# A change to a kernel

A Trainium2 kernel in Tile. Each change is traced through the code before it is run; then its result is given, and at the end why.

## The inputs

From the reference program:

~~~python
D_MODEL = 1024
BATCH = 1
SEQ = 512
DEPTH = 1
N_MEM = 256
EPS = 1e-6
GLA_HEADS = 4
GLA_DK = D_MODEL // 16
GLA_DV = D_MODEL // 8
GLA_RANK = 16
GLA_GATE_NORMALIZER = 16.0
GLA_CHUNK = 64
MOBA_HEADS = 4
MOBA_DH = D_MODEL // 16
MOBA_BLOCK = 256
MOBA_TOPK = 3
MOBA_QBLOCK = 128
MEM_HEADS = 4
MEM_DH = D_MODEL // 16
GLA_QK_W = GLA_HEADS * GLA_DK
GLA_V_W = GLA_HEADS * GLA_DV
MOBA_W = MOBA_HEADS * MOBA_DH
MEM_W = MEM_HEADS * MEM_DH
D_MIX = GLA_V_W + MOBA_W + MEM_W
IN_SPLITS = (GLA_QK_W, GLA_QK_W, GLA_V_W, GLA_V_W, GLA_RANK, MOBA_W, MOBA_W, MOBA_W, MEM_W)
D_IN = sum(IN_SPLITS)
N_GROUPS = 4
EXPERTS_PER_GROUP = 8
N_EXPERTS = N_GROUPS * EXPERTS_PER_GROUP
MOE_TOPK = 2
MOE_FF = D_MODEL // 2
MOE_BLOCK = 128
LRU_WIDTH = D_MODEL
LRU_BLOCKS = 16
LRU_BLOCK_W = LRU_WIDTH // LRU_BLOCKS
LRU_C = 8.0
CONV_W = 4
ATT_HEADS = 16
ATT_HEAD_DIM = 64
ATT_WIDTH = ATT_HEADS * ATT_HEAD_DIM
Q_BLOCK = 128
D_FF = 4 * D_MODEL
PLE_DIM = 256
NORM_EPS = 1e-6
def setup_inputs(seed=0):
    out = dict(first_inputs(seed))
    for name, value in second_inputs(seed + 1).items():
        if name != "x":
            out[name + "_2"] = value
    return out
def setup_inputs(seed=0):
    import zlib
    import numpy as np
    out = dict(_drawn_inputs(seed))
    spreads = {}
    factors = {'mem_norm_g': 8.0,
     'gla_out_norm_g': 9.52,
     'moba_q_norm_g': 8.0,
     'moba_k_norm_g': 8.0,
     'mem_q_norm_g': 8.0,
     'mem_k_norm_g': 8.0,
     'b_router_group': 25.015,
     'b_router_expert': 4.367,
     'norm_mix_g_2': 5.909,
     'b_rgate_2': 25.37,
     'b_igate_2': 21.732,
     'norm_mlp_g_2': 12.289,
     'norm_ple_g_2': 200.0,
     'norm_final_g_2': 22.829,
     'ffn_norm_g': 3.431,
     'conv_b_2': 3.933,
     'w_ple_gate_2': 21.968,
     'p_2': 8.0,
     'w_ple_2': 8.0}
    for name, (base, spread) in spreads.items():
        noise = np.random.default_rng([zlib.crc32(name.encode()), seed]).standard_normal(out[name].shape)
        drawn = base * np.exp(spread * noise) if base else spread * noise
        out[name] = jnp.asarray(drawn.astype(out[name].dtype))
    for name, factor in factors.items():
        out[name] = (out[name] * factor).astype(out[name].dtype)
    return out
~~~

## The kernel

This version passes the check below. Parts that the changes do not touch are left out, as marked.

~~~python
from contextlib import ExitStack
from itertools import chain
import concourse.bass as bass
import concourse.tile as tile
from concourse import mybir
from concourse.masks import make_identity
F32 = mybir.dt.float32
F32R = mybir.dt.float32r
BF16 = mybir.dt.bfloat16
U32 = mybir.dt.uint32
I32 = mybir.dt.int32
AF = mybir.ActivationFunctionType
ALU = mybir.AluOpType
AX = mybir.AxisListType
PSUM = bass.MemoryType.PSUM
P = 128
S = 512
D = 1024
NT = S // P
KD = D // P
# ... lines 21 to 24 left out
SLOTS = 64
FF = 512
# ... lines 27 to 32 left out
def _program(tc, nc, es, I, out):
    cp = es.enter_context(tc.tile_pool(name="cp", bufs=1))
    wp = es.enter_context(tc.tile_pool(name="wp", bufs=2))
    ap_ = es.enter_context(tc.tile_pool(name="ap_", bufs=20))
    cnt = [0]
    def nm(s):
        cnt[0] += 1
        return f"{s}_{cnt[0]}"
# ... lines 41 to 48 left out
    def a4(shape, dt=F32):
        return ap_.tile(shape, dt, tag="a", name=nm("a"))
    def bank(t, shape):
        return banks[t][0].tile(list(shape), F32, tag=t, name=nm(t))
    def mm(shape=(P, 512)):
        return bank("mm", shape)
    def sc(shape=(P, 512)):
        return bank("sc", shape)
    def pvb(shape=(P, 512)):
        return bank("pv", shape)
    def tr(shape=(P, 4, P)):
        return bank("tr" if "tr" in banks else "pv", shape)
    def b32(ap):
        return ap.bitcast(F32)
    psum(mm=3, sc=2, tr=2, pv=1)
# ... lines 64 to 71 left out
    def load_gains(names, r0):
        raw = a4([P, P])
        nc.vector.memset(raw, 0.0)
        r = 0
        for name, n in names:
            src = I[name][0]
            if n == 1:
                for j in range(2):
                    nc.sync.dma_start(raw[r:r + 1, 64 * j:64 * j + 64], src.unsqueeze(0))
# ... lines 81 to 83 left out
            if name == "conv_w_2":
                src = src.rearrange("k (c p) -> (k c) p", p=P)
            else:
                src = src.rearrange("(c p) -> c p", p=P)
            nc.sync.dma_start(raw[r:r + n, :], src)
# ... lines 89 to 102 left out
    def rstd_of(pool, ss, dim, eps=EPS):
        n = ss.shape[1]
# ... lines 105 to 109 left out
    def split(hi, lo, src, scale=1.0):
        i = nc.scalar.activation(hi, src, AF.Identity, scale=scale)
        if isinstance(scale, float) and scale == 1.0:
            nc.vector.tensor_tensor(lo, src, b32(hi), op=ALU.subtract)
        else:
            nc.vector.scalar_tensor_tensor(lo, src, scale, b32(hi), op0=ALU.mult, op1=ALU.subtract)
        return i
# ... lines 117 to 123 left out
    def mmul(ps, lhs, rhs, start, stop, more=False):
        i = nc.tensor.matmul(ps, lhs, rhs, start=start, stop=stop, skip_group_check=more).ins
        key = ps.tensor.name
        if start and key in last_of:
            tc.add_manual_dep(i, last_of[key], no_sync, reason="bank order")
        if stop:
            last_of[key] = i.name
        chained(i)
# ... lines 132 to 148 left out
    def mm3(ps, lh, ll, rh, rl, first, last, more=False):
        mmul(ps, lh, rh, first, False, more)
        mmul(ps, lh, rl, False, False, more)
        mmul(ps, ll, rh, False, last, more)
    def load_w(src):
        parts = src if isinstance(src, list) else [src]
        kk = parts[0].shape[0] // P
        n = sum(s_.shape[1] for s_ in parts)
        w = wp.tile([P, kk, n], F32, tag="w", name=nm("w"))
        n0 = 0
        for s_ in parts:
            n1 = n0 + s_.shape[1]
# ... lines 161 to 163 left out
    class Halves:
        def __init__(self, shape):
            self.t = [a4([P, 4, shape[2]], F32R) for _ in range(2)]
# ... lines 167 to 169 left out
    class Stream:
        def __init__(self, pool, srcs, n_half=0):
            self.pool, self.srcs, self.i, self.n_half = pool, srcs, 0, n_half
            self.raw, self.hl, self.todo, self.pool_too, self.own = [], [], [], (), {}
# ... lines 174 to 176 left out
        def ahead(self, n, parts=1):
            self.tick(99)
            while len(self.hl) <= min(n, len(self.srcs) - 1):
                self.load(len(self.hl))
                w = self.raw[len(self.hl)]
                if len(self.hl) < self.n_half:
                    wh, wl = Halves(w.shape), Halves(w.shape)
                elif len(self.hl) in self.own:
                    wh, wl = self.own[len(self.hl)]
                else:
                    wh = self.pool.tile(list(w.shape), F32R, tag="wh", name=nm("wh"))
                    wl = self.pool.tile(list(w.shape), F32R, tag="wl", name=nm("wl"))
# ... lines 189 to 194 left out
                n_k = w.shape[1] // parts
# ... lines 196 to 213 left out
    def evac(dst, src, scale=None):
        ev[0] += 1
        if ev[0] % 2:
            if scale is None:
                nc.vector.tensor_copy(dst, src)
            else:
                nc.vector.tensor_scalar(dst, src, scale, None, op0=ALU.mult)
        else:
            if scale is None:
                nc.scalar.activation(dst, src, AF.Copy)
            else:
                nc.scalar.activation(dst, src, AF.Identity, scale=scale)
    V = nc.vector
    hpool_cm = tc.tile_pool(name="hp1", bufs=2, side="right")
# ... lines 228 to 233 left out
    def t8(shape, dt=F32):
        return t1.tile(list(shape), dt, tag="t8", name=nm("t8"), bufs=6)
    def t2(shape, dt=F32):
        return t1.tile(list(shape), dt, tag="t2", name=nm("t2"), bufs=8)
# ... lines 238 to 240 left out
    def load_rows(src, n, c0=0):
        ts = []
        for c in range(c0, n):
            t = a4([P, D])
            nc.sync.dma_start(t, src[c * P:(c + 1) * P, :])
# ... lines 246 to 252 left out
    st = Stream(hp, [w_in[:, c:c + 256] for c in (0, 256, 512, 768, 1552, 1808, 2064, 1024, 1280, 2320)]
                + [w_kv[:, 0:256], w_kv[:, 256:512]]
                + [w_out[:, c:c + 256] for c in range(0, D, 256)] + [I["w_ple_2"][0]])
# ... lines 256 to 277 left out
    eight = [mm() for _ in range(3)] + [sc() for _ in range(2)] + [tr((P, S)) for _ in range(2)] + [pvb()]
    hT = [a4([P, 2, S], F32R) for _ in range(KD)]
    WK = 2
    ss0 = t1.tile([P, NT], F32, name="ss0")
    for c in range(NT):
# ... lines 283 to 287 left out
        if c % 2:
            cs = slice((c - 1) * P, (c + 1) * P)
            for k in range(KD):
                q0 = k % 2 * 256
                i_ = split(hT[k][:, 0, cs], hT[k][:, 1, cs], eight[c // 2 * 4 + k // 2][:, q0:q0 + 256],
                           scale=gc("attn_norm_g", k))
                if (c, k) == (1, WK):
                    lr_after = i_
        if c == 1:
            i_ = split(w_lrh, w_lrl, w_lr)
# ... lines 298 to 300 left out
    junk0 = t8([P, D])
# ... lines 302 to 305 left out
    rt0 = rstd_of(t1, ss0, D)
    rsq0 = t1.tile([P, NT], F32, name="rsq0")
    V.tensor_tensor(rsq0, rt0, rt0, op=ALU.mult)
# ... lines 309 to 315 left out
    for m in range(2):
        q = a4([P, 2, S])
# ... lines 318 to 332 left out
    for m in range(2):
        sa = a4([P, 8, P])
# ... lines 335 to 341 left out
    def run(steps):
        for _ in steps:
            pass
    def fm1(consume):
        wh, wl = st.get(4)
        for m in range(2):
            ps = mm()
            for k in range(KD):
                mm3(ps, wh[:, k, m * P:(m + 1) * P], wl[:, k, m * P:(m + 1) * P],
                    hT[k][:, 0, :], hT[k][:, 1, :], k == 0, k == KD - 1)
# ... lines 352 to 355 left out
    def tm1(nch, consume, cc_hl):
        wh, wl = st.get(4)
        for c2 in range(nch // 2):
            ps = mm((P, 2, 256))
# ... lines 360 to 368 left out
    def h_hl(k, c):
        return hT[k][:, 0, c * P:(c + 1) * P], hT[k][:, 1, c * P:(c + 1) * P]
    lr_ps = mm()
    def lr(k):
        mm3(lr_ps[0:16, :], w_lrh[:, k, :], w_lrl[:, k, :], hT[k][:, 0, :], hT[k][:, 1, :], k == 0, k == KD - 1)
    expT, kinT, kenT = (a4([P, 2, S]) for _ in range(3))
# ... lines 375 to 383 left out
    def decay(m):
        gps_ = sc()
        mmul(gps_, w_gk[:, m * P:(m + 1) * P], lrT, start=True, stop=True)
# ... lines 387 to 389 left out
        act(ab, ab, AF.Exp, scale=-1.0)
        act(ab, ab, AF.Ln, bias=1.0)
        V.tensor_scalar(g16, gps_, bcol, 0.0, op0=ALU.add, op1=ALU.min)
        V.tensor_tensor(g16, g16, ab, op=ALU.subtract)
# ... lines 394 to 396 left out
        act(ec, cuf, AF.Exp, scale=1.0 / 16.0)
        act(g16, cuf, AF.Exp, scale=-1.0 / 16.0)
# ... lines 399 to 401 left out
        act(ke, ke, AF.Exp, scale=1.0 / 16.0)
# ... lines 403 to 409 left out
    for i, _ in enumerate(chain(fm1(lambda m, ps: q_ps.append(ps)), fm1(got_k))):
        if LR + i < KD:
            lr(LR + i)
        if i == RB[0]:
            rp = sc()
            mmul(rp, ones, dg.rearrange("p c t -> p (c t)"), True, True)
# ... lines 416 to 427 left out
    V.tensor_tensor(w_r, w_r, gffn.broadcast_to([P, KD, 36]), op=ALU.mult)
    w_rh = rp_.tile([P, KD, 36], F32R, name="w_rh")
    w_rl = rp_.tile([P, KD, 36], F32R, name="w_rl")
    split(w_rh, w_rl, w_r)
    iota64 = rp_.tile([P, SLOTS], F32, name="iota64")
    nc.gpsimd.iota(iota64, pattern=[[1, SLOTS]], base=1, channel_multiplier=0,
# ... lines 434 to 443 left out
    nc.gpsimd.iota(thr, pattern=[[SLOTS, 8]], base=SLOTS, channel_multiplier=0, allow_small_or_imprecise_dtypes=True)
# ... lines 445 to 447 left out
    mbq, mbk, mbv = (a4([P, NT, 256]) for _ in range(3))
# ... lines 449 to 451 left out
    def scaled(dst, ps, rtok, c2):
        for ci in range(2):
            c = 2 * c2 + ci
            evac(dst[:, c, :], ps[:, ci, :], scale=rtok[:, c:c + 1])
    def heads_normed(dst, ps, rtok, rsq, c2):
# ... lines 457 to 461 left out
        V.tensor_reduce(ss, sq, axis=AX.X, op=ALU.add)
# ... lines 463 to 468 left out
        def scale():
            V.tensor_tensor(d8, p8, rr.unsqueeze(2).broadcast_to([P, 8, 64]), op=ALU.mult)
        soon(6, scale)
# ... lines 472 to 476 left out
    def to_qz(qz, raw, pr, i):
# ... lines 478 to 480 left out
        for j in range(2):
            sl = slice(64 * j, 64 * j + 64)
            evac(qz[sl, pr, j, :], pt.rearrange("p c t -> p (c t)")[sl, :], scale=gqk[sl, i:i + 1])
# ... lines 484 to 488 left out
    memT, tiles = [], {"mbv": mbv}
# ... lines 490 to 492 left out
    def projections():
# ... lines 494 to 500 left out
        mkT = tiles["mkT"] = a4([P, 2, S])
# ... lines 502 to 510 left out
        def mem_rows(k2):
            memT.append(a4([P, 2, 2, N_MEM], F32R))
# ... lines 513 to 516 left out
            for k in range(2):
                split(memT[k2][:, k, 0, :], memT[k2][:, k, 1, :], pt[:, k, :], scale=gc("mem_norm_g", 2 * k2 + k))
        memq = a4([P, NT, 256])
# ... lines 520 to 527 left out
        rtm = rstd_of(t1, ssm, D)
        rsqm = t1.tile([P, 2], F32, name="rsqm")
        V.tensor_tensor(rsqm, rtm, rtm, op=ALU.mult)
# ... lines 531 to 540 left out
        for g in range(4):
            xt[g] = a4([P, NT, 256])
# ... lines 543 to 584 left out
    for n in range(7):
        c, par = n // 2, n % 2
        for m in range(2):
            ps = tr((P, P))
            for j in range(2):
                h = 2 * m + j
                mmul(ps[64 * j:64 * j + 64, :], kez[:, c, par, h * 64:(h + 1) * 64],
# ... lines 592 to 597 left out
    for c in range(NT):
        sl = slice(c * P, (c + 1) * P)
        pa = tr()
        for h in range(4):
            mmul(pa[:, h, :], kinT[:, h // 2, sl], qd[h // 2][:, h % 2, sl], start=True, stop=True)
        at = at_bufs[c % 2]
# ... lines 604 to 606 left out
        for h in range(4):
            mmul(po[:, h, :], at[:, h, :], gv[:, c, h * P:(h + 1) * P], start=True, stop=False)
            for par in range(2):
                n = 2 * c + par
                mmul(po[64 * par:64 * par + 64, h, :],
# ... lines 612 to 627 left out
    def weigh(u):
        (nk_of, scores, _, _, _), h, c = units[u]
        n = nk_of(c)
        src, sign = scores(h, c)
        mn = t1.tile([P, 1], F32, tag="mn", name=nm("mn"), bufs=4)
        if sign < 0:
            V.tensor_reduce(mn, src, axis=AX.X, op=ALU.min)
        else:
            V.tensor_reduce(mn, src, axis=AX.X, op=ALU.max)
# ... lines 637 to 639 left out
        act(p, src, AF.Exp, bias=mn, scale=float(sign), accum_out=rs)
        ri = t1.tile([P, 1], F32, tag="ri", name=nm("ri"), bufs=4)
        V.reciprocal(ri, rs)
        V.tensor_scalar(p, p, ri, None, op0=ALU.mult)
        ps_[u] = p
    def turn(u):
        (nk_of, _, _, kchunks, _), h, c = units[u]
# ... lines 647 to 653 left out
    def values(u):
        (nk_of, _, vname, kchunks, dst_k0), h, _ = units[u]
# ... lines 656 to 659 left out
        for b in range(kchunks):
            q0 = b * P if nk_of(0) == P else 0
            mmul(pv[0][64 * j:64 * j + 64, q0:], vtile[:, b, h * 64:(h + 1) * 64], PTs[u][:, b, q0:],
                 start=(b == 0), stop=(b == kchunks - 1))
        if j:
            m = a4([P, 2, S], F32R)
            split(m[:, 0, :], m[:, 1, :], pv[0])
            mixT[dst_k0 + h // 2] = m
    mqz, mkT = tiles["mqz"], tiles["mkT"]
    def moba_scores(h, c):
        n = (c + 1) * P
        ps = sc()
        mmul(ps[:, :n], mqz[:, h // 2, h % 2, c * P:(c + 1) * P], mkT[:, h // 2, :n], start=True, stop=True)
# ... lines 673 to 686 left out
    def wo_early():
        yield from proj
        for h in range(4):
# ... lines 690 to 692 left out
            m = a4([P, 2, S], F32R)
            split(m[:, 0, :], m[:, 1, :], pt.rearrange("p c t -> p (c t)"))
            mixT[h] = m
            yield 0.43
        for g, c2 in BEFORE:
            if c2 == 0:
                parts[g] = st.get(4)
            parts[g, c2] = mm((P, 2, 256))
            for ci in range(2):
                for _ in wo_part(parts[g, c2], *parts[g], 2 * c2 + ci, K1):
# ... lines 703 to 707 left out
    def mem_scores(h, c):
        cqz, ckT = tiles["cqz"], tiles["ckT"]
        ps = sc()
        mmul(ps[:, :N_MEM], cqz[:, h // 2, h % 2, c * P:(c + 1) * P], ckT[:, h // 2, :], start=True, stop=True)
# ... lines 712 to 733 left out
    tm_cm = tc.tile_pool(name="tm", bufs=2)
    tm = tm_cm.__enter__()
    wm_cm = tc.tile_pool(name="wm", bufs=7)
    wm = wm_cm.__enter__()
    pT = wm.tile([P, 2, 2, S], F32R, tag="wm", name="pT")
    st.own[len(st.srcs) - 1] = [wm.tile([P, 2, D], F32R, tag="wm", name=nm("wpl")) for _ in range(2)]
    rings = {"wm": wm, "w": wp, "wh": hp, "wl": hp}
    ring = ["wm"] * 4 + ["w"] * 2 + ["wh", "wl"] * 2 + ["wm"] * 3
    wi = [0]
    def wtile(shape):
        tag = ring[wi[0] % len(ring)]
        wi[0] += 1
        return rings[tag].tile(list(shape), F32, tag=tag, name=nm(tag))
    wg_d, wu_d, wd_d = I["w_gate"][0], I["w_up"][0], I["w_down"][0]
    def load_up(src, e, half):
        w = wtile([P, 4, FF])
        nc.sync.dma_start(w, src[e, half * 512:(half + 1) * 512, :].rearrange("(p k) f -> p k f", p=P))
        return w
    def load_down(e, half):
        w = wtile([P, 2, D])
        nc.sync.dma_start(w, wd_d[e].rearrange("(p k) f -> p k f", p=P)[:, 2 * half:2 * half + 2, :])
        return w
    def loads():
        gate, up_, down = (lambda e, h: load_up(wg_d, e, h)), (lambda e, h: load_up(wu_d, e, h)), load_down
        for e0 in range(0, N_EXPERTS, 4):
            for pr, fn in ((0, gate), (0, up_), (1, gate), (0, down), (1, up_), (1, down)):
                for half in range(2):
                    for e in range(2):
                        yield fn(e0 + 2 * pr + e, half)
    loads_ = loads()
    ahead = [next(loads_) for _ in range(4)]
    dr_cm = tc.tile_pool(name="dr", bufs=1, space=bass.MemoryType.DRAM)
    dr = dr_cm.__enter__()
    emb_d = dr.tile([P, NT, D], F32, name="emb_d")
    ss1 = tm.tile([P, NT, 4], F32, name="ss1", bufs=1)
# ... lines 769 to 772 left out
    def rms1():
        ss1t = tm.tile([P, NT], F32, name="ss1t", bufs=1)
        V.tensor_reduce(ss1t, ss1, axis=AX.X, op=ALU.add)
        norm.append(rstd_of(tm, ss1t, D))
    def got_o(g, c2, ps):
        xx = xt[g][:, 2 * c2:2 * c2 + 2, :]
        V.tensor_tensor(xx, xx, ps, op=ALU.add)
        def post():
            if len(x1T) == g:
                x1T.append(a4([P, 2, S]))
            hc = (g // 2, c2)
            if hc not in xh:
                xh[hc] = a4([P, 2, 4, P], F32R)
                xl[hc] = a4([P, 2, 4, P], F32R)
# ... lines 787 to 793 left out
            xr[:] = [tm.tile([P, 2, 256], F32R, tag=t, name=nm("xr"), bufs=b) for t, b in (("ohT", 2), (("sg", "hT")[c2], 1))]
# ... lines 795 to 798 left out
            for ci in range(2):
                c = 2 * c2 + ci
                junk = tm.tile([P, 256], F32, tag="junk", name=nm("junk"), bufs=1)
                rest.append(nc.scalar.activation(junk, xt[g][:, c, :], AF.Square, accum_out=ss1[:, c, g:g + 1]))
# ... lines 803 to 820 left out
    def turn_p():
        for k in range(2):
# ... lines 823 to 825 left out
            split(pT[:, k, 0, :], pT[:, k, 1, :], pt.rearrange("p c t -> p (c t)"))
    MARKS = {16: (5, 11), 4: (3,), (3, 0): (5, 11), (3, 1): (4, 7, 10)}
    for g, c2 in [(0, 0), (0, 1), (1, 1), (1, 0), (2, 0), (2, 1), (3, 0), (3, 1)]:
        if g not in parts:
            parts[g] = st.get(2 if g == 3 else 4)
        ps = parts.get((g, c2)) or mm((P, 2, 256))
# ... lines 832 to 835 left out
        n = sum(len(ks) for _, ks in todo)
        i = 0
        for c, ks in todo:
            for _ in wo_part(ps, *parts[g], c, ks):
# ... lines 840 to 850 left out
    def embed():
        for c in range(NT):
            cs = slice(c * P, (c + 1) * P)
            e = a4([P, D])
            for h in range(2):
                hs = slice(512 * h, 512 * h + 512)
                pp = (mm, sc)[h]()
# ... lines 858 to 866 left out
    def embed_some(n):
        for _ in range(n):
            next(emb_, None)
    EM = (0, 2, 1, 99)
    embed_some(EM[0])
    for f in posts:
        f()
        embed_some(EM[1])
    r1, = norm
    ltT = tm.tile([36, S], F32, tag="ohT", name="ltT", bufs=2)
    lp = tr()
    V.tensor_copy(ltT, lt_ps[0:36, :])
    for c in range(NT):
        tpose(lp[:, c, 0:36], ltT[:, c * P:(c + 1) * P], ident[0:36, 0:36])
    embed_some(EM[2])
    def rt(shape, dt=F32):
        n = nm("rt")
        return tm.tile([P] + list(shape), dt, tag=n, name=n, bufs=1)
    L = rt([4, 36])
    V.tensor_tensor(L, lp[:, :, 0:36], r1.unsqueeze(2).broadcast_to([P, 4, 36]), op=ALU.mult)
    V.tensor_tensor(L, L, b_r.unsqueeze(1).broadcast_to([P, 4, 36]), op=ALU.add)
    def first_max(v, n):
        m = rt([4])
        V.tensor_reduce(m, v, axis=AX.X, op=ALU.max)
        t = rt([4, n])
        V.tensor_tensor(t, v, m.unsqueeze(2).broadcast_to([P, 4, n]), op=ALU.is_equal)
        V.tensor_tensor(t, t, rev8[:, 0:n].unsqueeze(1).broadcast_to([P, 4, n]), op=ALU.mult)
        f = rt([4])
        V.tensor_reduce(f, t, axis=AX.X, op=ALU.max)
        V.tensor_tensor(t, t, f.unsqueeze(2).broadcast_to([P, 4, n]), op=ALU.is_equal)
        return m, t
    lg = L[:, :, 0:4]
    gm, ohg = first_max(lg, 4)
    ohg4 = ohg.unsqueeze(3).broadcast_to([P, 4, 4, 8])
    lem = rt([4, 4, 8])
    V.tensor_tensor(lem, L[:, :, 4:36].rearrange("p c (g e) -> p c g e", e=8), ohg4, op=ALU.mult)
    le = rt([4, 8])
    V.tensor_reduce(le, lem.rearrange("p c g e -> p c e g"), axis=AX.X, op=ALU.add)
    m1, oh1 = first_max(le, 8)
    le2 = rt([4, 8])
    V.scalar_tensor_tensor(le2, oh1, NEG, le, op0=ALU.mult, op1=ALU.add)
    m2, oh2 = first_max(le2, 8)
    sel = rt([4, 8])
    V.tensor_tensor(sel, oh1, oh2, op=ALU.add)
    Mb = rt([4, 32], BF16)
    V.tensor_tensor(Mb.rearrange("p c (g e) -> p c g e", e=8), sel.unsqueeze(2).broadcast_to([P, 4, 4, 8]), ohg4, op=ALU.mult)
    embed_some(EM[3])
    rk = tr((P, 4, 32))
    Mb2 = Mb.rearrange("p c e -> p (c e)")
    rk2 = rk.rearrange("p c e -> p (c e)")
    mmul(rk2, tri_b, Mb2, True, False)
    for s_ in range(1, 4):
        mmul(rk2[:, 32 * s_:], ones_b, Mb2[:, :128 - 32 * s_], False, s_ == 3)
    cn = tr((P, 32))
    for c in range(NT):
        mmul(cn, ones_b, Mb[:, c, :], c == 0, c == NT - 1)
    embed_some(99)
    pe_chain.clear()
    rsel = rt([4, 32])
    for e_ in (slice(0, 4), slice(4, 32)):
        V.scalar_tensor_tensor(rsel[:, :, e_], rk[:, :, e_], 1.0, Mb[:, :, e_], op0=ALU.add, op1=ALU.mult)
    cnt_e = rt([32])
    V.tensor_copy(cnt_e, cn)
    psum(mm=4, tr=2, yp=2)
    def dispatch(oh, nsl, XT):
        per = 512 // nsl if nsl >= 128 else 4
        for half in range(2):
            X = a4([P, 4, nsl])
            for k0 in range(0, 4, per):
                ps = mm((P, per, nsl))
                for kk in range(per):
                    for c in range(NT):
                        mmul(ps[:, kk, :], xh[half, c // 2][:, c % 2, k0 + kk, :], oh[:, c, :], c == 0, False)
                        mmul(ps[:, kk, :], xl[half, c // 2][:, c % 2, k0 + kk, :], oh[:, c, :], False, c == NT - 1)
                k = half * 4 + k0
                V.tensor_tensor(X[:, k0:k0 + per, :], ps,
                                gffn4[:, k:k + per].unsqueeze(2).broadcast_to([P, per, nsl]), op=ALU.mult)
            XT.append(X)
            yield
    class Experts:
        def __init__(self, XT, s0, ne, wg, wu, wd, oh_pair, g_of):
            self.XT, self.s0, self.ne, self.n = XT, s0, ne, ne * SLOTS
            self.wg, self.wu, self.wd, self.oh, self.g_of = wg, wu, wd, oh_pair, g_of
            self.rows = []
        def _up(self, ps, w, ks):
            for k in ks:
                for e in range(self.ne):
                    s0 = self.s0 + 64 * e
                    mmul(ps[64 * e:64 * e + 64, :], self.XT[k // 4][:, k % 4, s0:s0 + 64], w()[e][k // 4][:, k % 4, :],
                         k == 0, k == KD - 1)
        def gate(self, ks=range(KD)):
            if ks[0] == 0:
                self.gps = mm()
            self._up(self.gps, self.wg, ks)
        def prepare(self):
            n, ne = self.n, self.ne
            self.ohT = tm.tile([P, S], F32R, tag="ohT", name=nm("ohT"), bufs=2)
            tp = tr()
            for c in range(NT):
                tpose(tp[0:n, c, :], b32(self.oh[:, c, :]))
            nc.scalar.activation(self.ohT[0:n], tp[0:n].rearrange("p c t -> p (c t)"), AF.Copy)
            self.wsl = tm.tile([P, 2], F32, tag="wsl", name=nm("wsl"), bufs=3)
            wps = tr((P, 8))
            for c in range(NT):
                mmul(wps[0:n, 0:2 * ne + 2], self.oh[:, c, :], self.g_of(c), c == 0, c == NT - 1)
            V.tensor_reduce(self.wsl[0:n, 1:2], wps[0:n, 2 * ne:2 * ne + 2], axis=AX.X, op=ALU.add)
            for e in range(ne):
                sl = slice(64 * e, 64 * e + 64)
                V.tensor_reduce(self.wsl[sl, 0:1], wps[sl, 2 * e:2 * e + 2], axis=AX.X, op=ALU.add)
        def up(self):
            self.ups = mm()
            self._up(self.ups, self.wu, range(KD))
        def hidden(self):
            n, rsl = self.n, self.wsl[0:self.n, 1:2]
            self.sg = tm.tile([P, FF], F32, tag="sg", name=nm("sg"), bufs=1)
            by_chunk = lambda t: t[0:n].rearrange("p (j k) -> p k j", k=4)
            sg = self.sg[0:n].rearrange("p (k j) -> p k j", k=4)
            act(sg, by_chunk(self.gps), AF.Silu, scale=rsl)
            V.scalar_tensor_tensor(sg, by_chunk(self.ups), rsl, sg, op0=ALU.mult, op1=ALU.mult)
        def turn(self):
            n = self.n
            tp = tr()
            for f in range(4):
                tpose(tp[:, f, 0:n], self.sg[0:n, f * P:(f + 1) * P], ident[0:n, 0:n])
            self.hT = tm.tile([P, 4, P], F32, tag="hT", name=nm("hT"), bufs=1)
            nc.scalar.activation(self.hT[:, :, 0:n], tp[:, :, 0:n], AF.Copy)
        def down(self):
            for hf in range(2):
                yp = bank("yp", (P, 512))
                for f in range(4):
                    for e in range(self.ne):
                        mmul(yp[64 * e:64 * e + 64, :], self.hT[:, f, 64 * e:64 * e + 64],
                             self.wd()[e][f // 2][:, f % 2, hf * 512:(hf + 1) * 512], f == 0, f == 3)
                y = a4([P, 2, S], F32R)
                split(y[0:self.n, 0, :], y[0:self.n, 1, :], yp[0:self.n], scale=self.wsl[0:self.n, 0:1])
                self.rows.append(y)
    def sums(xs, after=None):
        def add(m):
            def f():
                ps = mm()
                ms = slice((m % 4) * P, (m % 4 + 1) * P)
                for i, x in enumerate(xs):
                    for t in range(2):
                        mmul(ps, x.rows[m // 4][0:x.n, t, ms], x.ohT[0:x.n], i + t == 0, i == len(xs) - 1 and t == 1)
                xx = x1T[m // 2][:, m % 2, :]
                V.tensor_tensor(xx, xx, ps, op=ALU.add)
                if after:
                    after(m)
            return f
        return [add(m) for m in range(KD)]
    it = rt([1])
    V.memset(it, 0.0)
    def overflow():
        pick, t32 = rt([32]), rt([32])
        V.tensor_tensor(pick, incl, it.broadcast_to([P, 32]), op=ALU.is_gt)
        V.tensor_tensor(t32, excl, it.broadcast_to([P, 32]), op=ALU.is_le)
        V.tensor_tensor(pick, pick, t32, op=ALU.mult)
        V.tensor_tensor(t32, e_iota, pick, op=ALU.mult)
        ef, ei = rt([1]), rt([1], I32)
        V.tensor_reduce(ef, t32, axis=AX.X, op=ALU.add)
        V.tensor_copy(ei, ef)
        V.tensor_tensor(t32, excl, pick, op=ALU.mult)
        b0 = rt([1])
        V.tensor_reduce(b0, t32, axis=AX.X, op=ALU.add)
        V.tensor_tensor(b0, it, b0, op=ALU.subtract)
        V.tensor_scalar(b0, b0, float(SLOTS), float(SLOTS), op0=ALU.mult, op1=ALU.add)
        t4 = rt([4, 32])
        pk = pick.unsqueeze(1).broadcast_to([P, 4, 32])
        rc, gcl = rt([4]), rt([4])
        V.tensor_tensor(t4, rsel, pk, op=ALU.mult)
        V.tensor_reduce(rc, t4, axis=AX.X, op=ALU.add)
        V.tensor_tensor(rc, rc, b0.broadcast_to([P, 4]), op=ALU.subtract)
        V.tensor_tensor(t4, G, pk, op=ALU.mult)
        V.tensor_reduce(gcl, t4, axis=AX.X, op=ALU.add)
        g2 = rt([4, 4], F32R)
# ... lines 1042 to 1048 stand in the diff
        def dyn(src, half):
            w = wm.tile([P, 4, FF] if src.shape[1] == D else [P, 2, D], F32, tag="wm", name=nm("wm"))
            src = src[bass.ds(e_reg, 1), :, :]
            if w.shape[1] == 4:
                src = src[:, 512 * half:512 * half + 512, :].rearrange("e (p k) f -> p (e k) f", p=P)
            else:
                src = src.rearrange("e (p k) f -> p (e k) f", p=P)[:, 2 * half:2 * half + 2, :]
            nc.sync.dma_start(w, src)
            return w
        class Blocks:
            def __init__(self, src):
                self.src, self.got = src, {}
            def __getitem__(self, half):
                if half not in self.got:
                    self.got[half] = dyn(self.src, half)
                return self.got[half]
        wg, wu, wd = [[Blocks(src)] for src in (wg_d, wu_d, wd_d)]
        XT = []
        for _ in dispatch(oh, SLOTS, XT):
            pass
        x = Experts(XT, 0, 1, lambda: wg, lambda: wu, lambda: wd, oh, lambda c: g2[:, c, :])
        x.gate()
        x.prepare()
        x.up()
        x.hidden()
        x.turn()
        x.down()
        for f in sums([x]):
            f()
        V.tensor_scalar(it, it, 1.0, None, op0=ALU.add)
    lam = gcols[:, col["lru_lambda_2"]:col["lru_lambda_2"] + 8]
    def l8():
        n = nm("l8")
        return tm.tile([P, 8], F32, tag=n, name=n, bufs=1)
    la_abs, sps, s2, pol = l8(), l8(), l8(), l8()
    coef = cp.tile([P, 8], F32, name="coef")
    nc.scalar.activation(la_abs, lam, AF.Abs)
    act(la_abs, la_abs, AF.Exp, scale=-1.0)
    V.tensor_scalar(s2, la_abs, 2.0, None, op0=ALU.add)
    V.reciprocal(s2, s2)
    V.tensor_tensor(sps, la_abs, s2, op=ALU.mult)
    V.tensor_tensor(s2, sps, sps, op=ALU.mult)
    V.memset(pol, 1.0 / 17.0)
    for n in (15, 13, 11, 9, 7, 5, 3, 1):
        V.tensor_tensor(pol, pol, s2, op=ALU.mult)
        V.tensor_scalar(pol, pol, 1.0 / n, None, op0=ALU.add)
    V.tensor_tensor(pol, pol, sps, op=ALU.mult)
    V.tensor_scalar(coef, lam, -1.0, 0.0, op0=ALU.mult, op1=ALU.max)
    V.scalar_tensor_tensor(coef, pol, 2.0, coef, op0=ALU.mult, op1=ALU.add)
    V.tensor_scalar(coef, coef, 8.0, None, op0=ALU.mult)
    hp2_cm = tc.tile_pool(name="hp2", bufs=2, side="right")
    w2 = I["w_in_2"][0]
    ORDER = [("qk", 0), ("v", 0), ("qk", 1), ("v", 1), ("qk", 2), ("qk", 3), ("qk", 4), ("v", 2), ("qk", 5), ("qk", 6),
             ("v", 3), ("qk", 7)]
    GATES = (((), (0,)), ((), (1,)), ((), ()), ((2,), (3,)))
    def plan2():
        def cols(src, n0):
            return src[:, n0:n0 + 256]
        p = []
        for b in range(4):
            for i in range(2):
                p.append(cols(w2, i * D + 256 * b))
                p += [cols(w2, 5 * D + 256 * m) for m in GATES[b][i]]
        p += [cols(I["w_br_lru_2"][0], 256 * g) for g in range(4)]
        for t, n in ORDER:
            if t == "v":
                p.append(cols(w2, 4 * D + 256 * n))
            else:
                p.append([w2[:, q * D + P * n:q * D + P * n + P] for q in (2, 3)])
        p += [cols(w2, 6 * D + 256 * g) for g in range(4)]
        p += [cols(I["w_br_att_2"][0], 256 * g) for g in range(4)]
        p += [cols(I["w_out_2"][0], 256 * g) for g in range(4)]
        up, down = I["w_mlp_up_2"][0], I["w_mlp_down_2"][0]
        ups = [[cols(up, q * D + 256 * g) for g in range(4)] for q in range(4)]
        downs = [[cols(down[q * D:(q + 1) * D, :], 256 * g) for g in range(4)] for q in range(4)]
        p += ups[0]
        for q in range(1, 4):
            p += ups[q] + downs[q - 1]
        p += downs[3]
        p += [cols(I["w_ple_gate_2"][0], 256 * g) for g in range(4)]
        return p
    st = Stream(None, plan2(), n_half=1)
    xT = x1T
    def xch(m):
        return xT[m // 2][:, m % 2, :]
    def scale_row(gname, m, new=a4):
        h = new([P, 2, S], F32R)
        split(h[:, 0, :], h[:, 1, :], xch(m), scale=gc(gname, m))
        return h
    xg, adds, sq2 = [], [], []
    def square_row(m):
        if m == 0:
            sq2[:] = [a4([P, 2, S]), a4([P, 2, S])]
# ... lines 1142 to 1153 left out
    def one_hot(q):
        oh = a4([P, NT, 4, SLOTS], F32R)
        for c in [slice(i, i + 1) for i in range(NT)] if q == 0 else [slice(0, NT)]:
            sh = [P, c.stop - c.start, 4, SLOTS]
            made = V.tensor_tensor(oh[:, c], rsel[:, c, 4 * q:4 * q + 4].unsqueeze(3).broadcast_to(sh),
                            iota64.unsqueeze(1).unsqueeze(1).broadcast_to(sh), op=ALU.is_equal)
        return oh, made
    oh, made = one_hot(0)
# ... lines 1162 to 1164 left out
    behind(V.tensor_tensor(eg, lg, gm.unsqueeze(2).broadcast_to([P, 4, 4]), op=ALU.subtract))
    act(eg, eg, AF.Exp)
    pg = rt([4])
    V.tensor_reduce(pg, eg, axis=AX.X, op=ALU.add)
    ed = rt([4])
    behind(V.tensor_tensor(ed, m2, m1, op=ALU.subtract))
    act(ed, ed, AF.Exp)
    wa, wb = rt([4]), rt([4])
    V.scalar_tensor_tensor(wa, ed, 1.0, pg, op0=ALU.add, op1=ALU.mult)
    V.reciprocal(wa, wa)
    V.tensor_tensor(wb, wa, ed, op=ALU.mult)
    gw, gw2 = rt([4, 8]), rt([4, 8])
    V.tensor_tensor(gw, oh1, wa.unsqueeze(2).broadcast_to([P, 4, 8]), op=ALU.mult)
    V.tensor_tensor(gw2, oh2, wb.unsqueeze(2).broadcast_to([P, 4, 8]), op=ALU.mult)
    V.tensor_tensor(gw, gw, gw2, op=ALU.add)
# ... lines 1180 to 1188 left out
    ov = tm.tile([P, 32, 8], F32, tag="junk", name="ov", bufs=1)
    behind(V.tensor_tensor(ov, cnt_e.unsqueeze(2).broadcast_to([P, 32, 8]), thr.unsqueeze(1).broadcast_to([P, 32, 8]), op=ALU.is_gt))
    ex = rt([32])
    V.tensor_reduce(ex, ov, axis=AX.X, op=ALU.add)
    incl = rt([32])
    V.tensor_tensor_scan(incl, ones[:, 0:32], ex, 0.0, op0=ALU.mult, op1=ALU.add)
    excl = rt([32])
    V.tensor_tensor(excl, incl, ex, op=ALU.subtract)
    n_ex = rt([1], I32)
    V.tensor_copy(n_ex, incl[:, 31:32])
    N_PAIRS = N_EXPERTS // 2
    groups = {}
    def weights(g):
        while len(groups) <= min(g + 2, 3 * N_PAIRS - 1):
            while len(ahead) < 4:
                ahead.append(next(loads_))
            groups[len(groups)] = [[ahead[e], ahead[2 + e]] for e in range(2)]
            del ahead[:4]
        return groups[g]
    def pair(p, XT, oh):
        g0, j = 6 * (p // 2), p % 2
        wg, wu, wd = [lambda g=g0 + i: weights(g) for i in ((0, 1, 3), (2, 4, 5))[j]]
        ohf = oh.rearrange("p c e s -> p c (e s)")
        sl = slice(2 * j * SLOTS, (2 * j + 2) * SLOTS)
        return Experts(XT, sl.start, 2, wg, wu, wd, ohf[:, :, sl], lambda c: Ghl[:, c, p, :])
    pe_chain.append(None)
    XT = []
    x = pair(0, XT, oh)
    for i, _ in enumerate(dispatch(oh.rearrange("p c e s -> p c (e s)"), 4 * SLOTS, XT)):
        x.gate(range(4 * i, 4 * i + 4))
    x.prepare()
    for p in range(N_PAIRS):
        last = p == N_PAIRS - 1
        if p % 2 == 0:
            nxt = pair(p + 1, XT, oh)
            fill = [lambda: nxt.gate(range(4)), lambda: nxt.gate(range(4, KD))]
        elif not last:
            oh, _ = one_hot(p // 2 + 1)
            XT = []
            nxt = pair(p + 1, XT, oh)
            rows_ = dispatch(oh.rearrange("p c e s -> p c (e s)"), 4 * SLOTS, XT)
            fill = [lambda: next(rows_), lambda: next(rows_)]
        else:
            rest = sums([before])
            fill = [lambda: [f() for f in rest[:4]], lambda: [f() for f in rest[4:]]]
        x.up()
        x.hidden()
        fill[0]()
        x.turn()
        fill[1]()
        if last:
            st.ahead(0)
            st.load(1)
        x.down()
        if not last:
            if p % 2:
                nxt.gate()
                for f in sums([before, x]):
                    f()
                if p == N_PAIRS - 3:
                    pe_chain.clear()
# ... lines 1250 to 1256 stand in the diff
    adds = sums([x], row_done)
    pe_chain.clear()
    for f in adds:
        f()
    hpool_cm.__exit__(None, None, None)
    wm_cm.__exit__(None, None, None)
    hp2 = hp2_cm.__enter__()
    st.pool = hp2
    tm_cm.__exit__(None, None, None)
    rp_cm.__exit__(None, None, None)
    psum(mm=4, sc=2, pv=2)
    a2_cm = tc.tile_pool(name="a2", bufs=4)
    a2p = a2_cm.__enter__()
    sm_cm = tc.tile_pool(name="sm", bufs=1)
    sm = sm_cm.__enter__()
    def rms_cols():
        ps = tr((P, NT))
        for c in range(NT):
            mmul(ps[:, c:c + 1], sq2[0][:, 0, c * P:(c + 1) * P], ones[:, 0:1], True, True)
        sst = sm.tile([P, NT], F32, tag="sst", name=nm("sst"), bufs=1)
        V.tensor_copy(sst, ps)
        rt_ = rstd_of(sm, sst, D)
        dg = sq2[0][:, 1, :]
        V.tensor_tensor(dg.rearrange("p (c t) -> p c t", t=P), ident.unsqueeze(1).broadcast_to([P, NT, P]),
                        rt_.unsqueeze(2).broadcast_to([P, NT, P]), op=ALU.mult)
        return rt_, dg
    def rms_row(dg):
        rp = tr((P, S))
        mmul(rp, ones, dg, True, True)
        rb = sm.tile([P, S], F32, tag="rb", name=nm("rb"), bufs=1)
        V.tensor_copy(rb, rp)
        return rb
    def rms_between(steps):
        for i, _ in enumerate(steps):
            if i == 3:
                rt_, dg = rms_cols()
            if i == 11:
                rb = rms_row(dg)
        return rt_, rb
    late = []
    def later(n, fn):
        late.append([n, fn])
    def tick_late():
        for e in late:
            e[0] -= 1
        due = [e for e in late if e[0] == 0]
        late[:] = [e for e in late if e[0] > 0]
        for e in due:
            e[1]()
    def fm_both(rows, new=mm):
        wh, wl = st.get(2)
        st.tick(2)
        pss = [new(), new()]
        for k in range(KD):
            for m in range(2):
                mm3(pss[m], wh[:, k, m * P:(m + 1) * P], wl[:, k, m * P:(m + 1) * P],
                    rows[k][:, 0, :], rows[k][:, 1, :], k == 0, k == KD - 1)
        return pss
    def tm_steps(nch, consume, cc_hl, fine=False):
        wh, wl = st.get(4 if fine else 1)
        for c2 in range(nch // 2):
            ps = mm((P, 2, 256))
# ... lines 1319 to 1328 left out
    def fm_pair(*a):
        for _ in fm_steps(*a):
            pass
    def fm_steps(rows, consume, fine=False):
        wh, wl = st.get(4 if fine else 1)
        for m in range(2):
            ps = mm()
# ... lines 1336 to 1348 left out
    for i, n in enumerate(("w_rgate_2", "w_igate_2")):
        src = I[n][0].rearrange("(m j) c d -> j c m d", j=2)
        for j in range(2):
            nc.sync.dma_start(bd[64 * j:64 * j + 64, :, i, :], src[j])
# ... lines 1353 to 1362 left out
    eg_t = [a2p.tile([P, 2, S], F32, tag="a2", name=nm("eg")) for _ in range(4)]
# ... lines 1364 to 1369 left out
    def lru(b):
# ... lines 1371 to 1401 left out
        def rest():
            act(th, la, AF.Tanh)
            act(la, la, AF.Exp, scale=-1.0)
# ... lines 1405 to 1421 left out
        def rest3():
            for i in range(2):
                V.tensor_tensor_scan(th[:, i, :], la[:, i, :], ic[:, i, :], 0.0, op0=ALU.mult, op1=ALU.add)
                V.tensor_tensor(th[:, i, :], th[:, i, :], ug[:, i, :], op=ALU.mult)
                y = a4([P, 2, S], F32R)
                split(y[:, 0, :], y[:, 1, :], th[:, i, :])
# ... lines 1428 to 1458 left out
    psum(mm=2, sc=3, tr=2, pv=1)
    tp_cm = tc.tile_pool(name="at", bufs=1)
    at = tp_cm.__enter__()
# ... lines 1462 to 1478 left out
    yatt = [a4([P, 2, S]) for _ in range(4)]
    HALF = [slice(0, 64), slice(64, 128)]
    kts, vts = {}, {}
    def got_qk(hp_):
        def f(i, ps):
            qf = at.tile([P, S], F32, tag="qf", name=nm("qf"), bufs=1)
            if i == 0:
                assert hp_ < 2 or 8 * (hp_ - 1) - 1 in sps_
                V.scalar_tensor_tensor(qf, ps, 0.125, rb, op0=ALU.mult, op1=ALU.mult)
                for e in range(2):
                    qq, ql = qqs[hp_ % 2][e], qls[hp_ % 2][e]
                    own, oth = HALF[e], HALF[1 - e]
                    nc.scalar.activation(qq[own, :], qf[own, :], AF.Copy)
                    nc.sync.dma_start(b32(qq[oth, :]), b32(qq[own, :]))
                    nc.gpsimd.tensor_tensor(ql[own, :], qf[own, :], b32(qq[own, :]), op=ALU.subtract)
            else:
                V.tensor_tensor(qf, ps, rb, op=ALU.mult)
                kts[hp_] = []
                for e in range(2):
                    kt = at.tile([P, S], F32R, tag="kt", name=nm("kt"), bufs=4)
                    own, oth = HALF[e], HALF[1 - e]
                    nc.scalar.activation(kt[own, :], qf[own, :], AF.Copy)
                    nc.gpsimd.tensor_tensor(kt[oth, :], qf[own, :], b32(kt[own, :]), op=ALU.subtract)
                    kts[hp_].append(kt)
        return f
    def got_v2(g):
        vts[2 * g], vts[2 * g + 1] = a4([P, NT, 4, 64], F32R), a4([P, NT, 4, 64], F32R)
        def f(c2, ps):
            for ci in range(2):
                c = 2 * c2 + ci
                for j in range(2):
                    v = vts[2 * g + j][:, c, :, :]
                    src = ps[:, ci, j * P:(j + 1) * P].rearrange("p (e d) -> p e d", d=64)
                    split(v[:, 0::3, :], v[:, 1:3, :], src, scale=rtok[:, c:c + 1])
# ... lines 1513 to 1516 left out
    live, sps_, pvs = {}, {}, {}
    def scores(u):
# ... lines 1519 to 1521 left out
        ps = sc()
        kt = kts[hp_][e][:, 0:max(n, 256)]
        mmul(ps[:, 0:max(n, 256)], qqs[hp_ % 2][e][:, cs], kt, True, False)
        mmul(ps[:, 0:max(n, 256)], qls[hp_ % 2][e][:, cs], kt, False, False)
        mmul(ps[:, cs], ident_b, negm, False, True)
# ... lines 1527 to 1529 left out
        act(ab, ab, AF.Exp, scale=-1.0)
        act(ab, ab, AF.Ln, bias=1.0)
        V.scalar_tensor_tensor(ab, z, 0.0, ab, op0=ALU.max, op1=ALU.add)
        su = at.tile([P, S], F32, tag="su", name=nm("su"), bufs=2)[:, 0:n]
        V.tensor_tensor_scan(su[:, ::-1], ab[:, ::-1], ab[:, ::-1], 0.0, op0=ALU.add, op1=ALU.max)
        V.tensor_tensor(su, z, su, op=ALU.subtract)
# ... lines 1536 to 1553 left out
        live[u] = ah
    def values(u):
# ... lines 1556 to 1562 left out
        for t in range(2):
            mmul(pv[:, q0:], v, live[u][:, t, :n], kc == 3 and t == 0, kc == 0 and t == 1, True)
        if kc == 0:
            own, oth = HALF[e], HALF[1 - e]
            y = yatt[hp_ // 2][own, hp_ % 2, :]
            nc.scalar.activation(y, pv[oth, :], AF.Copy)
            V.tensor_tensor(y, pv[own, :], y, op=ALU.add)
# ... lines 1570 to 1574 left out
    def others():
# ... lines 1576 to 1584 left out
        ga.extend([a4([P, 2, S]), a4([P, 2, S])])
        for g in range(2):
            yield from fm_steps(xg, got_ga(2 * g), fine=True)
    for _ in fm_steps(xg, got_qk(0)):
        pass
    for _ in tm_steps(NT, got_v2(0), xg_hl):
# ... lines 1591 to 1594 left out
    for _ in fm_steps(xg, got_qk(1), fine=True):
# ... lines 1596 to 1626 left out
    psum(mm=6, pv=2)
    xp_cm = tc.tile_pool(name="xp", bufs=8)
    xp = xp_cm.__enter__()
    def x4(shape, dt):
        return xp.tile(shape, dt, tag="xp", name=nm("xp"))
# ... lines 1632 to 1639 left out
    for m in range(KD):
        y = x4([P, 2, S], F32R)
        split(y[:, 0, :], y[:, 1, :], yatt[m // 2][:, m % 2, :])
        yah.append(y)
    merged = []
    def got_br2(m0):
        def f(j, ps):
# ... lines 1647 to 1649 left out
            y = a4([P, 2, S], F32R)
            split(y[:, 0, :], y[:, 1, :], t)
# ... lines 1652 to 1669 left out
    gfin = fp.tile([P, D], F32, name="gfin")
# ... lines 1671 to 1673 left out
    def mlp_up(q):
        nonlocal rb
        hid = []
        def got(j, ps):
# ... lines 1678 to 1680 left out
            h = a4([P, 2, S], F32R)
            split(h[:, 0, :], h[:, 1, :], t)
            hid.append(h)
        for g in range(4):
            if q == 0 and g == 0:
                pss = fm_both(xg)
                _, rb = rms_between(fm_steps(xg, lambda j, ps: pss.append(ps), fine=True))
                for i in range(4):
                    got(i, pss[i])
            elif q or g > 1:
                fm_pair(xg, got)
# ... lines 1692 to 1701 left out
    emb = [a4([P, D]) for _ in range(NT)]
# ... lines 1703 to 1706 left out
    junk = fp.tile([P, 256], F32, name="junk")
    for g in range(4):
        gs = slice(g * 256, (g + 1) * 256)
        wh, wl = st.get()
        gps_ = []
        for ks in (range(5), range(5, KD)) if g == 0 else (range(KD),):
            for c in range(NT):
                cs = slice(c * P, (c + 1) * P)
                if ks[0] == 0:
                    gps_.append(mm((P, 256)))
# ... lines 1717 to 1722 left out
        if g == 0:
            rtok, _ = rms_cols()
            for c in range(NT):
                t = a4([P, D])
# ... lines 1727 to 1732 left out
            def finish(g, c, gp):
                gs = slice(g * 256, (g + 1) * 256)
                s_ = fp.tile([P, 256], F32, tag="s_", name=nm("s_"), bufs=3)
                act(s_, gp, AF.Sigmoid, scale=rtok[:, c:c + 1])
# ... lines 1737 to 1739 left out
                nc.scalar.activation(junk, xx, AF.Square, accum_out=ss[:, c, g:g + 1])
                if g < 3:
                    nc.gpsimd.tensor_tensor(xx, xx, gfin[:, gs], op=ALU.mult)
                if g == 2:
                    V.tensor_reduce(s3[:, c:c + 1], ss[:, c, 0:3], axis=AX.X, op=ALU.add)
                    V.tensor_scalar(s3[:, c:c + 1], s3[:, c:c + 1], 1.0 / D, EPS, op0=ALU.mult, op1=ALU.add)
            def last(c):
                xx = x_[c]
                rr = rstd_of(fp, ss[:, c, 3:4], D, s3[:, c:c + 1])
# ... lines 1749 to 1754 left out
                else:
                    nc.scalar.activation(xx[:, 0:512], xx[:, 0:512], AF.Copy, scale=rr)
# ... lines 1757 to 1776 left out
def kernel(**inputs):
# ... lines 1778 to 1782 left out
    for name in _INS:
        a = _np.ascontiguousarray(inputs[name])
        arrays[f"in_{name}_dram"] = a
        aps[name] = nc.dram_tensor(f"in_{name}_dram", a.shape, mybir.dt.from_np(a.dtype), kind="ExternalInput").ap()
    out = nc.dram_tensor("out_0_dram", (1, S, D), F32, kind="ExternalOutput").ap()
# ... lines 1788 to 1791 left out
~~~

## The check

Each version is built for the chip and then run in the instruction-level simulator with its race detector on. The run must end, and the outputs must be finite and agree with the reference within bounds. A version can fail by a data race, a semaphore race, a deadlock, NaN or inf, wrong values, a read of memory that it has not written, or a refusal by the build. The simulator fills memory that was never written with NaN and refuses most reads of bytes that still belong to an earlier tile. Tile gives a tile its slot at its first write; tiles of one tag take their slots in the order in which the code first writes them, while other ready work may be reordered; a deadlock over slots is found when the kernel is built.

## Change 1, to the kernel above

~~~diff
--- before.py
+++ after.py
@@ -1042,7 +1042,7 @@
         for i, t in ((0, gcl), (2, r1)):
             V.tensor_copy(g2[:, :, i], t)
             V.tensor_tensor(g2[:, :, i + 1], t, b32(g2[:, :, i]), op=ALU.subtract)
-        oh = a4([P, NT, SLOTS], F32R)
+        oh = tm.tile([P, NT, SLOTS], F32R, tag="junk",name="ohov",bufs=1)
         V.tensor_tensor(oh, rc.unsqueeze(2).broadcast_to([P, NT, SLOTS]),
                         iota64.unsqueeze(1).broadcast_to([P, NT, SLOTS]), op=ALU.is_equal)
         e_reg = nc.sync.value_load(ei[0:1, 0:1], min_val=0, max_val=N_EXPERTS - 1)
@@ -1250,7 +1250,7 @@
                     n_extra = nc.values_load(n_ex[0:1, 0:1], min_val=0, max_val=16)
                     with tc.If(n_extra > 0):
                         with tc.For_i(0, n_extra, 1):
-                            V.tensor_scalar(it, it, 1.0, None, op0=ALU.add)
+                            overflow()
                     pe_chain.append(None)
             nxt.prepare()
             before, x = x, nxt
~~~

### Trace

1. Hunk 1: in `overflow()`, `oh` moves from `a4` (pool `ap_`, tag "a", 20 slots) to `tm`, tag "junk", one slot, name "ohov". Its shape [P, 4, 64] F32R is unchanged. Hunk 2: the `For_i` body under `If(n_extra > 0)` becomes `overflow()` instead of the bare increment of `it`. This brings in the `rt` tiles, six "wm" loads, "a" tiles, "ohT", "wsl", "sg", "hT", and banks of "mm", "tr" and "yp".

2. Size of "junk": the earlier `junk` is [P, 256] F32, 1024 bytes. `ov` is [P, 32, 8] F32, 1024 bytes. "ohov" is 4*64*4 = 1024 bytes, so the slot does not grow.

3. Who holds "junk" when the loop starts? `ov` is last read by `V.tensor_reduce(ex, ov, ...)`, before the pair loop. No printed tile takes the tag between that line and the `If`. Inside one trip, "ohov" is written by the `is_equal` and read by `dispatch` and by `prepare` (transposes and `wps`). Nothing else in the trip asks for the tag, so one slot suffices. Trip 2 rewrites it after the back-edge barrier.

4. Does the body advance? Its last line is `V.tensor_scalar(it, it, 1.0, ...)`, so the increment survives exactly once. Trip 0 has it=0: `pick` marks the expert with incl > 0 and excl <= 0, and b0 = (0-0)*64+64 = 64. Ranks 65 to 128 therefore map to 1..64, matching `iota64` with base 1. A second block of that expert has it=1 and b0 = 128. The last trip has it = n_extra-1, still below the final `incl`.

5. Names: `incl`, `excl`, `n_ex` and `rsel` are assigned before the pair loop. `G` and `e_iota` have their writers in omitted lines, which cannot be checked. `r1`, `iota64` and `gffn4` belong to the earlier router and dispatch code.

6. "wm" slots: can six dynamic loads starve? At p=13 `nxt.gate()` calls `weights(42)`, so groups 42 to 44 exist. The ring has 13 entries. Group 42 is loads 168..171, entries 12,0,1,2, all "wm", and free after the gate. Group 43 is 172..175, entries 3..6: one "wm". Group 44 is 176..179, entries 7..10: one "wm". Two of seven slots stay held and five are free. `overflow` takes wg0, wg1, wu0, wu1, wd0; the sixth, wd1, waits for wg0, whose readers precede it within the same trip. `pT` and the two "wpl" tiles end with the embedding. No cycle.

7. "a" slots: `x1T` 4, `xh` 4, `xl` 4, the current one-hot for pairs 14 and 15 1, its `XT` 2, making 15. The rows of `before` and `x` were consumed by `sums([before, x])`. `overflow` adds two X and two y, giving 19 of 20. With `oh` in "junk" one slot is spare.

8. PSUM: `nxt.gps` holds one of four "mm" banks through the loop. The dispatch bank frees, then `gps` and `ups` take two, and `sums` takes one after `hidden`. "tr" has `tp` and `wps` on two banks; "yp" has two. In `dispatch(oh, 64, XT)` per = 4, so four 64-column groups share a bank. Each finishes before the next start flag clears the bits, so no partial sum is lost.

9. "ohT" has two slots; both old tiles are spent, and `nxt.prepare()` comes after the `If`. "sg" and "hT" have one each, and pair 13 is done with them. "wsl" has three.

10. Operands: "ohov" F32R meets `xh`/`xl` F32R and `g2` F32R with 4 columns; `wps[0:64, 0:4]` is then reduced over 0:2 and 2:4, as `g2` is filled. `ohT[0:64]` and `rows[0:64]` agree at K=64. `dyn` uses the same (p k) row split as `load_up` and `load_down`, and `e_reg` is read on sync, which issues those DMAs.

11. PE order: `pe_chain.clear()` before the block and `append(None)` after keep loop instructions off the outer chain, although `chained` is left out. `x1T` is read and written on Vector with Tile's waits; its later readers come after the block.

12. Space: the new `rt` tiles are 128+128+512+64 and five of at most 32 bytes, about 1 KiB. The total cannot be formed from printed lines, so this stays a small risk.

13. Weighing: slots, banks and indices all close. The riskiest access is "ohov" on the single "junk" slot, closed by the reduce of `ov` into `ex` ahead of the loop. Remaining doubts are the unseen space total and the dynamic loads. The forecast is that the version passes.

Verdict before the run: it passes the check (chance of passing: 70 in 100).

### Result

The version deadlocked.

~~~text
DeadlockException: Deadlock detected!
Tile mm_1054_5950 (needed by I-5897, BassTileConditionalBlock from kernel.py::1251) is waiting for a slot of tag 'mm' of pool 'mm_552' (bufs=4); only 1 of that tag's slots is held (by mm_1031_5810), but this control-flow block can't start until as many are free as its body uses.
Tile w_1097_6172 (needed by I-6173, InstDMACopy from kernel.py::750) is waiting for a slot of tag 'w' of pool 'wp' (bufs=2); all of that tag's slots are held by w_1025_5781, w_1026_5783.
Tile wh_1102_6200 (needed by I-6201, InstDMACopy from kernel.py::754) is waiting for a slot of tag 'wh' of pool 'hp1' (bufs=2); all of that tag's slots are held by wh_1027_5785, wh_1033_5813.
Tile wl_1103_6202 (needed by I-6203, InstDMACopy from kernel.py::754) is waiting for a slot of tag 'wl' of pool 'hp1' (bufs=2); all of that tag's slots are held by wl_1032_5811, wl_1034_5815.
If the tiles on a line above must be live at the same time, raise bufs= for their tag or give some of them another tag.
  line 1788, in kernel: with tile.TileContext(nc) as tc:
~~~

## Trying a fix

The block at line 1251 waits for 'mm': one of four slots is held by mm_1031_5810. That bank is the `gps` of pair 14, opened by `nxt.gate()` before the `If` and read only by `hidden()` after it. The body opens twelve "mm" tiles (two in `dispatch`, `gps`, `ups`, eight in `sums`), so it needs all four slots. Hunk 2 set this off. The w, wh and wl lines are later loads queued behind groups 43 and 44. The same slip waits in "wm": those groups hold two of seven slots, while `dyn` makes six tiles. Moving the gate alone would leave groups 42 and 43 holding five. The repair tried here gates pair 14 after the block and also stops prefetch at group 41 until then.

~~~diff
--- before.py
+++ after.py
@@ -1200,5 +1200,5 @@
     groups = {}
     def weights(g):
-        while len(groups) <= min(g + 2, 3 * N_PAIRS - 1):
+        while len(groups) <= min(g + 2, 3 * N_PAIRS - (1 if g > 3 * N_PAIRS - 7 else 7)):
             while len(ahead) < 4:
                 ahead.append(next(loads_))
@@ -1243,5 +1243,6 @@
         if not last:
             if p % 2:
-                nxt.gate()
+                if p != N_PAIRS - 3:
+                    nxt.gate()
                 for f in sums([before, x]):
                     f()
@@ -1253,4 +1254,5 @@
                             overflow()
                     pe_chain.append(None)
+                    nxt.gate()
             nxt.prepare()
             before, x = x, nxt
~~~

At the block all four "mm" slots and all seven "wm" slots can be free, against needs of four and six. "a" holds 15 and the body adds four. `weights(42)` first runs after the block and then loads groups 42 to 44, so ring order is kept. Remaining risks are the left-out chaining lines, space, and a fault inside `overflow()` that the deadlock hid. None is visible in the printed lines, so a pass is likelier than not. Chance of passing: 80 in 100.

The patched version passed the check.

The run confirms that the fault is gone and that `overflow()` builds with `oh` in "junk"; the patched version was not run on a chip. Nothing printed shows that `n_extra` was above 0 in the run. The kernel before the change also passed, with a body that computes nothing, so the loop may well have made no trip, and the values that `overflow()` computes are not shown to be right. It cures the fault, giving up the gate of pair 14 ahead of the block and the loads of groups 42 to 44 before it, even with `n_extra` 0. The "wm" shortage and the cap at group 41 were not tested alone, so neither is proven.

## Why change 1 failed

A control-flow block whose body uses none of the held tiles of a tag starts only when as many of that tag's slots are free as its body uses (up to `bufs`), by the message's own rule. Reuse inside the body does not lower that need, and a tile whose reader has to wait for the block cannot free its slot for it.

Before the change the body was one increment of `it`, which takes no tile, so a bank held across the block did no harm.

On a chip. The build stops while the instructions are being ordered, so no program exists and nothing reaches a chip.

The trace in hindsight. Step 8 went wrong. It wrote that "`nxt.gps` holds one of four "mm" banks through the loop", then that "The dispatch bank frees", and counted slots as they recycle in straight-line code. It never asked what the block needs free at its start. Listing the `mm()` calls in `overflow()` against `psum(mm=4, tr=2, yp=2)` and the held `gps` would have shown it.

Step 6 made the same error: "the sixth, wd1, waits for wg0". Its count of two held and five free agrees with the ring. Under the block rule, six tiles against five free likely is a second shortage, though the message does not name 'wm' and no run tested it alone. In the patched version none of these groups is loaded before the block. Step 13 closed "slots, banks and indices" on those two counts.

To carry over. When a body under `tc.If` or `tc.For_i` gains tiles, count per tag all that it uses (up to `bufs`) and add those held across the block that it does not use; the sum must not exceed `bufs`.
